# A change to a kernel

A Trainium2 kernel in raw Bass. Each change is traced through the code before it is run; then its result is given, and at the end why.

## The inputs

From the reference program:

~~~python
D_MODEL = 1024
BATCH = 1
SEQ = 512
DEPTH = 1
GRID_W = 64
N_MEM = 256
HEAD_DIM = 64
MIX_WIDTH = D_MODEL
POOL_WIDTH = MIX_WIDTH // 4
POOL_WINDOWS = (2, 4, 8, 16)
POOL_GROUP = POOL_WIDTH // len(POOL_WINDOWS)
MLSTM_WIDTH = MIX_WIDTH // 4
MLSTM_HEADS = MLSTM_WIDTH // HEAD_DIM
MLSTM_CHUNK = 128
MLSTM_CONV = 5
ATTN_Q_WIDTH = MIX_WIDTH // 2
ATTN_Q_HEADS = ATTN_Q_WIDTH // HEAD_DIM
ATTN_KV_HEADS = ATTN_Q_HEADS // 4
ATTN_KV_WIDTH = ATTN_KV_HEADS * HEAD_DIM
Q_BLOCK = 128
ROPE_THETA = 10000.0
IN_SPLITS = (POOL_WIDTH, MLSTM_WIDTH, MLSTM_WIDTH, MLSTM_WIDTH, MLSTM_WIDTH,
             2 * MLSTM_HEADS, 2 * MLSTM_HEADS, ATTN_Q_WIDTH, ATTN_KV_WIDTH, ATTN_KV_WIDTH)
IN_COLS = sum(IN_SPLITS)
CA_HEADS = 4
CA_WIDTH = D_MODEL // 2
CA_HEAD_DIM = CA_WIDTH // CA_HEADS
N_EXPERTS = 16
EC_CAPACITY_FACTOR = 2
D_FF_EXPERT = 2 * D_MODEL
EPS = 1e-6
F32 = jnp.float32
CTX_LEN = 256
MLA_HEADS = 8
MLA_NOPE = 64
MLA_ROPE = 32
MLA_V = 64
Q_LORA = 256
KV_LORA = 128
def setup_inputs(seed=0):
    out = dict(first_inputs(seed))
    for name, value in second_inputs(seed + 1).items():
        if name != "x":
            out[name + "_2"] = value
    return out
def setup_inputs(seed=0):
    import zlib
    import numpy as np
    out = dict(_drawn_inputs(seed))
    spreads = {}
    factors = {'mlstm_norm_g': 3.433,
     'q_norm_g': 8.0,
     'k_norm_g': 8.0,
     'norm_mem_g': 5.406,
     'ctx_2': 5.752,
     'b_mod_2': 8.0,
     'norm_g_2': 8.0,
     'g_cq_2': 8.0,
     'w_uq_2': 5.453,
     'g_ckv_2': 8.0,
     'rpb_2': 55.545}
    for name, (base, spread) in spreads.items():
        noise = np.random.default_rng([zlib.crc32(name.encode()), seed]).standard_normal(out[name].shape)
        drawn = base * np.exp(spread * noise) if base else spread * noise
        out[name] = jnp.asarray(drawn.astype(out[name].dtype))
    for name, factor in factors.items():
        out[name] = (out[name] * factor).astype(out[name].dtype)
    return out
~~~

## The kernel

This version passes the check below. Parts that the changes do not touch are left out, as marked.

~~~python
import math
from contextlib import ExitStack
import numpy as np
import concourse.bass as bass
from concourse import mybir
F32 = mybir.dt.float32
F32R = mybir.dt.float32r
ACT = mybir.ActivationFunctionType
ALU = mybir.AluOpType
AX = mybir.AxisListType.X
P = 128
D = 1024
KD = D // P
S = 512
T = S // P
N_MEM = 256
HD = 64
# ... lines 18 to 34 left out
NTOK = S + CTX
KT2 = NTOK // P
MLA_H, NOPE, ROPE = 8, 64, 32
QK_MLA = NOPE + ROPE
Q_LORA, KV_LORA = 256, 128
# ... lines 40 to 77 left out
class Banks:
# ... lines 79 to 83 left out
        self.next = 0
    def take(self, n):
        return [self.take_at(None) for _ in range(n)]
    def take_at(self, bank):
        if bank is None:
            bank = self.next
            self.next = (bank + 1) % NBANK
        g = self.used[bank] * NBANK + bank
        self.used[bank] += 1
        return g
    def last(self, bank):
        return (self.used[bank] - 1) * NBANK + bank
    def at(self, g):
        return self.psum[:, g % NBANK, :]
    def acquire(self, pe, g):
        if g >= NBANK:
            pe.wait_ge(self.free_sem[g % NBANK], g // NBANK)
    def filled(self, ins, g):
        ins.then_inc(self.full_sem[g % NBANK], 1)
    def full(self, eng, g):
        eng.wait_ge(self.full_sem[g % NBANK], g // NBANK + 1)
    def release(self, ins, g):
        ins.then_inc(self.free_sem[g % NBANK], 1)
    def drained(self, eng, g):
        eng.wait_ge(self.free_sem[g % NBANK], g // NBANK + 1)
def build(nc, a, out):
    ctx = ExitStack()
    pe, act, dve, pool, sp = nc.tensor, nc.scalar, nc.vector, nc.gpsimd, nc.sync
    with ctx:
        sems = {}
        def sem(name):
            if name not in sems:
                sems[name] = ctx.enter_context(nc.semaphore(name))
            return sems[name]
        def sb(name, cols, parts=P):
            return ctx.enter_context(nc.sbuf_tensor(name, [parts, cols], F32))
        psum = ctx.enter_context(nc.psum_tensor("psum", [P, NBANK, BANK], F32))
        B = Banks(nc, ctx, psum)
# ... lines 122 to 125 left out
        W = sb("work_area", 10304)
# ... lines 127 to 131 left out
        def rounded(name, o, *dims, base=ring_at):
            return nc.alloc_sbuf_tensor_at(name, [P, *dims], F32R, offset=base + 4 * o)
# ... lines 134 to 139 left out
        def sm(n, parts=P):
# ... lines 141 to 152 left out
        def slot(s):
            return ring[:, s * SLOT:(s + 1) * SLOT]
        ident = const[:, C_ID:C_ID + P]
# ... lines 156 to 168 left out
        g_cq_col, g_ckv_col = column["g_cq_2"], column["g_ckv_2"]
        stat = sm(64)
# ... lines 171 to 283 left out
        lora_hi = rounded("lora_hi", 7 * SLOT, KD, KV_LORA + ROPE + Q_LORA)
        part_hi = rounded("part_hi", 2 * SLOT, 4, KD, P)
        square_junk, dve_junk = slot(6)[:, 0:D], slot(6)[:, D:2 * D]
        g_row = slot(6)[:, 2048:2048 + D]
        oaT = cut(slot(6), 0, 4, S)
        kn_hi = rounded("kn_hi", 6 * SLOT + 2048, MLA_H // 2, NTOK)
        kn_lo = rounded("kn_lo", 6 * SLOT + 2048 + MLA_H // 2 * NTOK, MLA_H // 2, NTOK)
        kr_parts = rounded("kr_parts", 3072, NTOK, base=extra_at)
        qn_hi, qn_lo = rounded("qn_hi", 0, MLA_H // 2, S, base=hn_at), rounded("qn_lo", 2048, MLA_H // 2, S, base=hn_at)
# ... lines 293 to 299 stand in the diff
        uq = cut(W, 4096, 2, MLA_H * QK_MLA)
        ukv = cut(W, 5632, MLA_H, NOPE + HD)
        cq = cut(W, 6656, T, Q_LORA)
        cqT = cut(W, 7680, 2, S)
        rope2_t = [cut(W, 8704 + i * 128, MLA_H, 2, 8) for i in range(2)]
# ... lines 305 to 307 left out
        recip_mla, max_mla = extra[:, 2048:2048 + S], cut(extra, 2048 + S, T, 2 * ROPE)
# ... lines 309 to 332 left out
        def by_rows(v, lo=0, hi=GRID_H):
# ... lines 334 to 336 left out
        def copy(eng, o, i, scale=None, bias=None):
            if eng is act:
                kw = {}
                if scale is not None:
                    kw["scale"] = scale
                if bias is not None:
                    kw["bias"] = bias
                return act.activation(o, i, ACT.Identity, **kw)
            if scale is None and bias is None:
                return dve.tensor_copy(o, i)
            if scale is None:
                return dve.tensor_scalar(o, i, bias, None, ALU.add)
            if bias is None:
                return dve.tensor_scalar(o, i, scale, None, ALU.mult)
            return dve.tensor_scalar(o, i, scale, bias, ALU.mult, ALU.add)
# ... lines 352 to 402 left out
        def three_passes(g, o, w, x, weights_move=False):
            pairs = []
            for k in range(w[0].shape[1]):
                (wh, wl), (xh, xl) = ([half[:, k, :] for half in v] for v in (w, x))
# ... lines 407 to 412 stand in the diff
                pe.wait_ge(mark, t + 1)
                B.acquire(pe, g)
                for k in range(4):
                    ins = pe.transpose(B.at(g)[:, k * P:(k + 1) * P], src[:, t, (4 * half + k) * P:(4 * half + k + 1) * P], ident)
                B.filled(ins, g)
        def drain_tiles(eng, groups, dst, scale, bias=None):
            for i, g in enumerate(groups):
                t, half = i // 2, i % 2
                if (half == 0) == (eng is act):
# ... lines 422 to 426 left out
        def product(g, o, pairs):
            for i, (l, r) in enumerate(pairs):
                ins = pe.matmul(o, l, r, start=(i == 0), stop=(i == len(pairs) - 1))
            return ins
# ... lines 431 to 471 left out
        def attention(heads, width, q_at, k_at, v_at, dv, pbuf, ptbuf, o_out, step=1, late=True, turners=(act, dve), bias=None,
# ... lines 473 to 512 left out
            def scores_pe(first):
                pieces = [k_at(heads[units[u][0]][units[u][2]], units[u][1]) for u in range(first, first + step)]
                for s in range(len(pieces[0])):
                    for u in range(first, first + step):
# ... lines 517 to 519 left out
                        at, keys = pieces[u - first][s]
# ... lines 521 to 563 left out
            def take_turns(eng, u):
                n, q, j = u // T, u % T // nj, u % nj
                for m in range(banks_each):
                    piece = u * banks_each + m
                    if turner(piece) is eng:
# ... lines 569 to 572 left out
                        copy(eng, dst, turn_at(piece).rearrange("p (k q) -> p k q", k=per_turn)).then_inc(taken[eng], 1)
            def on_act():
                for kind, i in order:
                    if kind == "S":
                        act.wait_ge(maxed, maxed_before + i + 1)
                        p = pbuf[i % np_]
                        if bias is None:
                            if i >= np_:
                                act.wait_ge(turned, base[pe] + (i - np_ + 1) * banks_each)
                            act.activation(p, score_at(i), ACT.Exp, bias=neg_max(i), accum_out=sums(i)).then_inc(exped, 1)
                        else:
                            act.activation(p, p, ACT.Exp, scale=-1.0, bias=neg_max(i), accum_out=sums(i)).then_inc(exped, 1)
# ... lines 585 to 588 left out
            def on_dve():
# ... lines 590 to 597 left out
                for kind, i in order:
# ... lines 599 to 621 left out
                    else:
                        c, qt, _ = units[i * T]
# ... lines 624 to 632 left out
            def at(lo, hi):
                return lambda score: score[:, lo:hi]
# ... lines 635 to 711 left out
        def rest_of_w_out(lo, hi):
            for k in range(lo, hi):
                pool.wait_ge(in_rounded, out1_count["w", k])
                pool.tensor_tensor(w_out_lo[:, k, :], w_out[:, k, :], w_out_hi[:, k, :].bitcast(F32),
                                   ALU.subtract).then_inc(in_split, 1)
# ... lines 717 to 720 left out
        def rest_of_ymix(*chunks):
            for k in chunks:
                pool.wait_ge(in_rounded, out1_count["y", k])
                pool.tensor_tensor(ymix_lo[:, k, :], ymixT[:, k, :], ymix_hi[k].bitcast(F32), ALU.subtract).then_inc(in_split, 1)
# ... lines 725 to 731 left out
        def rest_of_in_parts(lo, hi):
            for i in range(lo, hi):
                b, c, n, o, _ = in_parts[i]
                pool.wait_ge(in_rounded, i + 1)
                pool.tensor_tensor(w_in_lo[b][:, :, c:c + n], w_in[b][:, :, c:c + n],
                                   w_hi[:, :, o:o + n].bitcast(F32), ALU.subtract).then_inc(in_split, 1)
        def in_part(i):
            b, c, n, o, _ = in_parts[i]
# ... lines 740 to 756 left out
        def hT_split_dve():
            dve.wait_ge(sem("hT_rounded"), 1)
            B.full(dve, g_gate[0])
            dve.tensor_tensor(hT_lo[:], hT, hT_hi[:].bitcast(F32), ALU.subtract).then_inc(hT_split, 1)
# ... lines 761 to 780 left out
        def project_act():
# ... lines 782 to 796 left out
            for i, g in enumerate(g_aq):
                half, t = i // T, i % T
# ... lines 799 to 811 left out
        def pool_dve():
# ... lines 813 to 822 left out
            for c, lo, hi, s in ((0, 0, 64, p1[0:64, 0, w]), (0, 64, 128, p2[64:128, 0, w]),
                                 (1, 0, 64, p3[0:64, w]), (1, 64, 128, p1[64:128, 1, w])):
                link(dve.tensor_tensor(d_pool[lo:hi, c, :], s, inv_n[lo:hi, c, :], ALU.mult))
                dve.tensor_tensor(d_pool[lo:hi, c, :], d_pool[lo:hi, c, :], upad[lo:hi, c, w],
                                  ALU.subtract).then_inc(sem("pooled"), 1)
# ... lines 828 to 852 left out
        def conv_act():
            for c in range(4):
                act.wait_ge(sem("conv"), c + 1)
                act.activation(qkT[:, c, :], qkT[:, c, :], ACT.Silu).then_inc(sem("qk_silu"), 1)
# ... lines 857 to 875 left out
        def gates_act():
            act.wait_ge(sem("neg_abs_f"), 1)
            act.activation(e_f, e_f, ACT.Exp).then_inc(sem("exp_ready"), 1)
# ... lines 879 to 897 left out
        def silu_c_act():
            B.drained(act, g_columns[0])
            for v, name in enumerate(("c_2", "c_ctx_2")):
                act.activation(mod_c[:, v, :], column[name], ACT.Silu).then_inc(sem("silu_c"), 1)
# ... lines 902 to 1094 left out
        def mlstm_mean_dve():
            dve.wait_ge(sem("ml_squares"), 1)
            link(dve.tensor_reduce(stat[:, 0:16].rearrange("p (t h) -> p t h", t=T), htmp, AX, ALU.add))
            dve.tensor_scalar(stat[:, 16:32], stat[:, 0:16], 1.0 / HD, EPS, ALU.mult, ALU.add).then_inc(sem("head_means"), 1)
        def mlstm_root_act():
            act.wait_ge(sem("head_means"), 2)
            act.activation(stat[:, 0:16], stat[:, 16:32], ACT.Sqrt).then_inc(sem("head_roots"), 1)
        def mlstm_recip_dve():
            dve.wait_ge(sem("head_roots"), 2)
            dve.reciprocal(stat[:, 16:32], stat[:, 0:16]).then_inc(sem("recip_ready"), 1)
# ... lines 1105 to 1170 left out
        half = lambda h: slice((h // 4) * HD, (h // 4 + 1) * HD)
# ... lines 1172 to 1222 left out
        def query_weights_dve():
            dve.wait_ge(sem("ca_wq_in"), 16)
            for k in range(KD):
                dve.wait_ge(in_rounded, WQ_ROUNDED + k + 1)
                dve.scalar_tensor_tensor(out=ca_wq_lo[:, k, :], in0=ca_wq[:, k, :], scalar=gain["norm_mem_g"][:, k:k + 1],
                                         in1=ca_wq_hi[:, k, :].bitcast(F32), op0=ALU.mult, op1=ALU.subtract).then_inc(hT_split, 1)
# ... lines 1229 to 1273 left out
        def ca_wo_pool():
            pool.wait_ge(in_rounded, CA_WO_ROUNDED)
            pool.tensor_tensor(ca_wo_lo[:], ca_wo, ca_wo_hi[:].bitcast(F32), ALU.subtract).then_inc(in_split, 1)
# ... lines 1277 to 1302 left out
        def route_pe():
# ... lines 1304 to 1306 left out
            for t in range(T):
                for gt in g_h3[2 * t:2 * t + 2]:
                    B.drained(pe, gt)
# ... lines 1310 to 1345 left out
        def route_act():
            B.drained(act, g_logit[0])
            act.activation(aff, aff, ACT.Exp).then_inc(sem("exp_ready"), 1)
# ... lines 1349 to 1357 left out
        def route_dve():
# ... lines 1359 to 1370 left out
            dve.tensor_tensor(aff, aff, stat[:, 40:44].unsqueeze(2).to_broadcast([P, T, N_EXP]), ALU.mult).then_inc(sem("aff"), 1)
# ... lines 1372 to 1491 left out
        def experts_act():
            with act.Fori(0, PAIRS) as p:
# ... lines 1494 to 1498 left out
                for e in range(2):
                    gu_done(act, p, e)
                    for b in range(2):
                        act.activation(silu_g[:, b, :], psum[:, b, :], ACT.Silu).then_inc(silu_ready, 1)
# ... lines 1503 to 1509 left out
        def experts_dve():
            link(dve.memset(stat[:, 0:1], 0.0))
            dve.memset(stat[:, 1:2], 0.0).then_inc(added, 1)
# ... lines 1513 to 1546 left out
        N_LORA = N_CKV + Q_LORA
# ... lines 1548 to 1550 left out
        BLOCK = dict(lora=0, kb=1, za=2, qb=3, zb=4, vb=5, g=6)
# ... lines 1552 to 1556 left out
        def block_view(b):
            n = columns_of(b)
            return blk[HOME[b]][:, 0:KD * n].rearrange("p (k c) -> p k c", k=KD)
        def block_lo(b):
            n = columns_of(b)
            return blk_lo[HOME[b]][:, 0:KD * n].rearrange("p (k c) -> p k c", k=KD)
        PLACE = (3, 2, 0, 1)
        at_place = lambda c: part_hi[:, PLACE[c]]
        parts = [(BLOCK["lora"], 0, N_LORA, lora_hi)]
        parts += [(BLOCK[n], c * P, P, at_place(c)) for n in ("za", "kb", "qb", "zb") for c in range(4)]
        parts += [(BLOCK["vb"], (PLACE[c] - 2) % 4 * P, P, at_place(c)) for c in range(4)]
# ... lines 1568 to 1573 stand in the diff
            if used is not None:
                B.full(act, used)
            act.activation(high[:], block_view(b)[:, :, c:c + n], ACT.Identity).then_inc(w_rounded, 1)
        def rest_of_parts(lo, hi):
# ... lines 1578 to 1589 stand in the diff
                before = [i for i in range(b) if HOME[i] == HOME[b]]
                if before:
                    B.full(sp, last_of_block[before[-1]])
                o = 0
                for c0, n in blocks[b]:
                    sp.dma_start(block_view(b)[:, :, o:o + n], w2[:, c0:c0 + n].rearrange("(k p) c -> p k c", p=P)
                                 ).then_inc(block_loaded[HOME[b]], 16)
                    o += n
        g_ckvc, g_kbc = B.take_at(ADD_BANKS[0]), [B.take_at(ADD_BANKS[1])]
        def keys_ctx_pe():
# ... lines 1600 to 1608 left out
            pe.wait_ge(block_loaded[HOME[BLOCK["kb"]]], loads_until(BLOCK["kb"]))
# ... lines 1610 to 1672 left out
        h2_rounded, h2_split = sem("h2_rounded"), sem("h2_split")
        def x2_split(eng):
            tile = lambda v, t: v[:, :, t * P:(t + 1) * P]
            for t in range(T + 1):
                if t < T:
                    drain_tiles(eng, g_x2[2 * t:2 * t + 2], tile(h2T, t), mod[:, KD:, 0], mod[:, 0:KD, 0])
                    if eng is act:
                        for g in g_x2[2 * t:2 * t + 2]:
                            B.drained(act, g)
                        act.activation(tile(h2_hi, t), tile(h2T, t), ACT.Identity).then_inc(h2_rounded, 1)
                        if t == 1:
                            round_part(PART["za"])
                if eng is dve and t >= 1:
                    dve.wait_ge(h2_rounded, t)
                    dve.tensor_tensor(tile(h2_lo, t - 1), tile(h2T, t - 1), tile(h2_hi, t - 1).bitcast(F32),
                                      ALU.subtract).then_inc(h2_split, 1)
        h2 = (h2_hi, h2_lo)
# ... lines 1690 to 1698 stand in the diff
            for t, g in enumerate(g_lora):
# ... lines 1700 to 1713 stand in the diff
                B.acquire(pe, groups[c])
                three_passes(groups[c], B.at(groups[c]), w, h2)
        norm_kv_act, norm_kv_dve = rms_rows(ckv[:, :, 0:KV_LORA], ckv[:, :, 0:KV_LORA], KT2, KV_LORA, sem("ckv_n"))
        norm_q_act, norm_q_dve = rms_rows(cq, cq, T, Q_LORA, sem("cq_n"))
        def mla_in_act():
            for c in range(1, 4):
                round_part(PART["za"] + c)
            for t, g in enumerate(g_lora):
                B.full(act, g)
                act.activation(cq[:, t, :], B.at(g)[:, N_CKV:N_LORA], ACT.Identity)
                B.release(copy(act, ckv[:, t, :], B.at(g)[:, 0:N_CKV]), g)
            for g in g_lora:
# ... lines 1726 to 1738 stand in the diff
            t0, t1 = (r[:, 0:n] for r in rope2_t)
            link(dve.tensor_tensor(t0, x1, sin, ALU.mult))
            link(dve.tensor_tensor(t1, x2, sin, ALU.mult))
            link(dve.tensor_tensor(x1, x1, cos, ALU.mult))
            link(dve.tensor_tensor(x2, x2, cos, ALU.mult))
            link(dve.tensor_tensor(x1, x1, t1, ALU.subtract))
            return dve.tensor_tensor(x2, x2, t0, ALU.add)
        cos2, sin2 = (const[:, c:c + 64].rearrange("p (t a f) -> p t a f", t=T, a=2) for c in (C_COS2, C_SIN2))
        def mla_in_dve():
            norm_kv_dve()
            kr = ckv[:, 0:T, KV_LORA:].rearrange("p t (a x f) -> p t a x f", a=2, x=2)
# ... lines 1750 to 1769 stand in the diff
                B.drained(pe, g)
            for i, g in enumerate(g_qr):
                B.acquire(pe, g)
                for t in (2 * i, 2 * i + 1):
                    ins = product(g, B.at(g)[:, t % 2 * 256:t % 2 * 256 + 256].rearrange("p (h c) -> p h c", h=MLA_H),
# ... lines 1775 to 1799 stand in the diff
                for j in range(2):
# ... lines 1801 to 1807 stand in the diff
                for t in range(T):
# ... lines 1809 to 1814 stand in the diff
            for c in range(2):
                for j in range(2):
                    h = 2 * i + j
# ... lines 1818 to 1832 stand in the diff
            act.activation(kr_parts[3 * ROPE:3 * ROPE + 1, :], ones[3 * ROPE:3 * ROPE + 1, 0:1].to_broadcast([1, NTOK]), ACT.Identity)
# ... lines 1834 to 1873 stand in the diff
                v = qr_parts[lo_rows, h, :]
                B.release(dve.tensor_tensor(v, B.at(g)[lo_rows, :], v.bitcast(F32), ALU.subtract), g)
        def mla_queries_dve(i):
            dve.wait_ge(h2_rounded, QN_ROUNDED[i])
            B.release(dve.tensor_tensor(qn_lo[:, i, :], B.at(g_qn[i]), qn_hi[:, i, :].bitcast(F32), ALU.subtract), g_qn[i])
        pairs2 = [(2 * i, 2 * i + 1) for i in range(4)]
        g_oa = [B.take_at(6) for c in range(MLA_PAIRS)]
        g_row_sums = [B.take_at(ROWS_BANK) for c in range(MLA_PAIRS)]
# ... lines 1882 to 1885 left out
        max_rows_taken = sem("at_taken_act")
        scored0, exped0, maxed0 = (units_before[n] for n in ("scored", "exped", "maxed"))
        turned0, taken0 = turns_before[pe], turns_before[act]
# ... lines 1889 to 1900 left out
        rows_of_head = lambda j: slice(j * NOPE, (j + 1) * NOPE)
        POOL_STEPS = 5
        def summed_at(i):
            c, kt = i // KT2, i % KT2
            return POOL_STEPS + c * (KT2 - 1) + max(kt, 1)
        def score_pair(i):
            return 0 if i > 3 * KT2 and i % 2 == 1 else 4
        def score_bank(i, j):
            return psum[:, score_pair(i) + j, :]
# ... lines 1910 to 1926 stand in the diff
                                    start=False, stop=True)
            ins.then_inc(scored, 1)
        def maxima_turn_pe(c):
            pe.wait_ge(maxed, maxed0 + (c + 1) * T)
            if c == 0:
                B.drained(pe, before_rows)
            if c >= 3:
                B.drained(pe, g_row_sums[c - 3])
            for qt in range(T):
                ins = pe.transpose(psum[0:2 * ROPE, ROWS_BANK, qt * P:(qt + 1) * P], max_mla[:, qt, :], ident)
            ins.then_inc(turned, 1)
        def exact_scores_pe(i):
            c, kt = i // KT2, i % KT2
            keys = slice(kt * P, (kt + 1) * P)
            if i == 0:
                for g in before_scores:
                    B.drained(pe, g)
            elif i < 3 * KT2 + 1:
# ... lines 1945 to 1956 stand in the diff
            ins.then_inc(scored, 1)
        def mla_values_pe(i):
            c, kt = i // KT2, i % KT2
            g = g_oa[c]
            if i == 0:
                for gv in g_va:
                    B.drained(pe, gv)
            if kt == 0:
# ... lines 1965 to 1970 left out
            if kt == KT2 - 1:
                B.filled(ins, g)
        def mla_sums_pe(c):
            pe.wait_ge(sem("pool_step"), summed_at(c * KT2 + KT2 - 1))
            pe.wait_ge(max_rows_taken, taken0 + min(c + 3, MLA_PAIRS))
            B.acquire(pe, g_row_sums[c])
            for j in range(2):
                ins = pe.matmul(psum[rows_of_head(j), ROWS_BANK, :], ones[:, 0:HD], pt_sums[c % 2][:, j, :],
# ... lines 1979 to 1998 stand in the diff
                    mla_sums_pe(c - 1)
            mla_values_pe(N_TILES - 1)
        def max_rows_act(c):
            act.wait_ge(turned, turned0 + c + 1)
            for j in range(2):
                row = 3 * ROPE
                ins = act.activation(qr_parts[row:row + 1, 2 * c + j, :], psum[j * ROPE:j * ROPE + 1, ROWS_BANK, :],
                                     ACT.Identity)
# ... lines 2007 to 2012 stand in the diff
                if i >= N_PT:
                    act.wait_ge(sem("pool_step"), summed_at(i - N_PT))
                first = score_pair(i)
                act.activation(pt_mla[i % N_PT], psum[:, first:first + 2, :], ACT.Exp).then_inc(exped, 1)
                if kt == T and c + 1 < MLA_PAIRS:
                    max_rows_act(c + 1)
                if i in (2, 7, 12, 14):
                    round_part(PART["kb"] + (2, 7, 12, 14).index(i))
        def rough_maxima_dve(c, qt):
            dve.wait_ge(scored, scored_at["rough", c, qt])
            v = flat_psum[:, 0:4 * BANK].rearrange("p (j k) -> p j k", j=2)[:, :, 0:NTOK]
            dve.tensor_reduce(max_mla[:, qt, 0::ROPE], v, AX, ALU.max, negate=True).then_inc(maxed, 1)
        def mla_out_dve(c):
            g = g_oa[c]
            B.full(dve, g)
            B.release(dve.tensor_tensor(oaT[:, c, :], B.at(g), oaT[:, c, :], ALU.mult), g)
        def mla_divide_dve(c):
            g = g_row_sums[c]
            B.full(dve, g)
            B.drained(dve, g_oa[c])
            link(dve.reciprocal(recip_mla, B.at(g)))
            B.release(dve.tensor_tensor(oaT[:, c, :], oaT[:, c, :], recip_mla, ALU.mult), g)
# ... lines 2035 to 2042 stand in the diff
                if c + 1 < MLA_PAIRS:
                    for qt in range(T):
# ... lines 2045 to 2047 left out
            mla_out_dve(MLA_PAIRS - 1)
            mla_divide_dve(MLA_PAIRS - 1)
# ... lines 2050 to 2060 left out
        B.next = 4
# ... lines 2062 to 2064 left out
        def na_in_pe():
# ... lines 2066 to 2070 left out
            for i, g in enumerate(g_vb):
                half, t = i // T, i % T
                for n in (2 * half, 2 * half + 1):
                    part(PART["vb"] + n)
                high = part_hi[:, 2 - 2 * half:4 - 2 * half].rearrange("p q k c -> p k q c")
# ... lines 2076 to 2078 left out
        def na_in_drain(eng):
# ... lines 2080 to 2096 left out
            for i, g in enumerate(g_vb):
                half, t = i // T, i % T
                drain(eng, g, vb[:, t, 256 * half:256 * (half + 1)], B.at(g)[:, 0:256])
# ... lines 2100 to 2103 left out
        def na_keys(h, qt):
            keys = lambda t: kbT[odd(h), h // 2, t * P:(t + 1) * P]
# ... lines 2106 to 2137 left out
        out_parts = [(oaT, oa_hi[:], oa_lo[:], None, g_na_end), (obT[:, :, 0:S], ob_hi[:], ob_lo[:][:, :, 0:S], (sem("ob_wrapped"), 1), g_na_end)]
# ... lines 2139 to 2161 left out
        def round_out_part(i):
            whole, high, low, landed, used = out_parts[i]
# ... lines 2164 to 2167 left out
            act.activation(high, whole, ACT.Identity).then_inc(out_rounded, 1)
        def rest_of_out_parts(lo, hi):
            for i in range(lo, hi):
                whole, high, low, landed, used = out_parts[i]
                pool.wait_ge(out_rounded, i + 1)
                pool.tensor_tensor(low, whole, high.bitcast(F32), ALU.subtract).then_inc(out_split, 1)
        def y_pe():
# ... lines 2175 to 2189 left out
            for k in range(KD):
                pe.wait_ge(out_split, OUT_W[k] + 1)
                pe.wait_ge(sem("yT_split"), k + 1)
                for n, g in enumerate(first):
                    last = out3_passes(g, 0, n, k)
                    if k == KD - 1:
                        B.filled(last, g)
            for i, g in enumerate(g_out3[2:], 2):
                B.acquire(pe, g)
                for k in range(KD):
                    last = out3_passes(g, i // 2, i % 2, k)
                B.filled(last, g)
        def out3_passes(g, t, n, k):
            t, n = slice(t * P, (t + 1) * P), slice(n * BANK, (n + 1) * BANK)
            wh, wl = (v[k // 4][:, k % 4, n] for v in (w_out2_hi, w_out2_lo))
# ... lines 2205 to 2262 left out
        def rest_of_y(j):
            dve.wait_ge(sem("yT_rounded"), j + 1)
            dve.tensor_tensor(yT_lo[:, j, :], yT[:, j, :], yT_hi[:, j, :].bitcast(F32), ALU.subtract).then_inc(sem("yT_split"), 1)
# ... lines 2266 to 2382 left out
        def second_loads():
# ... lines 2384 to 2387 left out
            sp.dma_start(g_row, row_of(a["final_norm_g"], D)).then_inc(sem("g_row_in"), 16)
            sp.wait_ge(slot_free[5], 3 * PAIRS)
            load_blocks(BLOCK["za"], BLOCK["za"] + 1)
# ... lines 2391 to 2396 stand in the diff
            for w in range(NA_KC):
                first = NA_KC - 1 - w
                for e, lo, n in ((0, 0, 2 * NA_KC), (1, w // 8 * NA_KC, NA_KC)):
# ... lines 2400 to 2414 left out
        def _(_):
# ... lines 2416 to 2423 left out
        def _(_):
# ... lines 2425 to 2439 left out
            mlstm_norm_pool()
            rest_of_ymix(4, 5, 6, 2, 3, 7)
            ca_wo_pool()
# ... lines 2443 to 2449 stand in the diff
            rest_of_parts(PART["qb"], PART["g"] + 8)
            rest_of_out_parts(0, 1)
            rest_of_parts(PART["g"] + 8, PART["g"] + 12)
            rest_of_out_parts(1, 2)
            rest_of_parts(PART["g"] + 12, len(parts))
            rest_of_out_parts(2, len(out_parts))
        @block.tensor
        def _(_):
# ... lines 2458 to 2487 left out
        def _(_):
# ... lines 2489 to 2536 left out
        def _(_):
# ... lines 2538 to 2594 left out
~~~

## The check

Each version is built for the chip and then run in the instruction-level simulator with its race detector on. The run must end, and the outputs must be finite and agree with the reference within bounds. A version can fail by a data race, a semaphore race, a deadlock, NaN or inf, wrong values, a read of memory that it has not written, or a refusal by the build. The simulator fills memory that was never written with NaN and refuses most reads of bytes that still belong to an earlier tile.

## Change 1, to the kernel above

~~~diff
--- before.py
+++ after.py
@@ -293,7 +293,7 @@
         qr_parts = rounded("qr_parts", 5 * SLOT, MLA_H, S)
         kr_copies = hn_flat[:, 3072:3072 + KT2 * 3 * ROPE].rearrange("p (t i c) -> p t i c", t=KT2, i=3)
         q_rope = cut(hn_flat, 2048, T, MLA_H, ROPE)
-        q_copies = slot(2)[:, 0:T * MLA_H * 3 * ROPE].rearrange("p (t h i c) -> p t h i c", t=T, h=MLA_H, i=3)
+        q_copies = slot(0)[:, 0:T * MLA_H * 3 * ROPE].rearrange("p (t h i c) -> p t h i c", t=T, h=MLA_H, i=3)
         ckv = cut(extra, 2048, KT2, KV_LORA + ROPE)
         va = cut(W, 0, KT2, MLA_H * HD)
         ckvT = W[:, 3072:3840]
@@ -407,6 +407,13 @@
                 for a_, b_ in ((wh, xh), (wh, xl), (wl, xh)):
                     pairs.append((b_, a_) if weights_move else (a_, b_))
             B.filled(product(g, o, pairs), g)
+        def some_passes(g, w, x, ks):
+            for k in ks:
+                (wh, wl), (xh, xl) = ([half[:, k, :] for half in v] for v in (w, x))
+                for n, (a_, b_) in enumerate(((wh, xh), (wh, xl), (wl, xh))):
+                    ins = pe.matmul(B.at(g), a_, b_, start=(k == 0 and n == 0), stop=(k == KD - 1 and n == 2))
+            if ks[-1] == KD - 1:
+                B.filled(ins, g)
         def turn_tiles(groups, src, mark, tiles=range(T)):
             for t, half in ((t, half) for t in tiles for half in range(2)):
                 g = groups[2 * t + half]
@@ -1568,6 +1575,10 @@
         parts += [(BLOCK["g"] + b, c * P, P, at_place(c)) for b in range(4) for c in range(4)]
         PART = dict(lora=0, za=1, kb=5, qb=9, zb=13, vb=17, g=21)
         w_rounded, w_split = sem("w_rounded"), sem("w_split")
+        za_last_lo = rounded("za_last_lo", 3072, KD, P)
+        def low_part(i):
+            b, c, n, _ = parts[i]
+            return za_last_lo[:] if i == PART["za"] + 3 else block_lo(b)[:, :, c:c + n]
         def round_part(i, used=None):
             b, c, n, high = parts[i]
             act.wait_ge(block_loaded[HOME[b]], loads_until(b))
@@ -1578,12 +1589,12 @@
             for i in range(lo, hi):
                 b, c, n, high = parts[i]
                 pool.wait_ge(w_rounded, i + 1)
-                pool.tensor_tensor(block_lo(b)[:, :, c:c + n], block_view(b)[:, :, c:c + n],
+                pool.tensor_tensor(low_part(i), block_view(b)[:, :, c:c + n],
                                    high[:].bitcast(F32), ALU.subtract).then_inc(w_split, 1)
         def part(i):
             b, c, n, high = parts[i]
             pe.wait_ge(w_split, i + 1)
-            return high, block_lo(b)[:, :, c:c + n]
+            return high, low_part(i)
         last_of_block = {}
         def load_blocks(lo, hi):
             for b in range(lo, hi):
@@ -1690,9 +1701,25 @@
         def tokens(t):
             return [v[:, :, t * P:(t + 1) * P] for v in h2]
         g_lora = B.take(T)
-        g_za = B.take(3)
+        g_za = B.take(2)
         g_cqT = B.take(2)
+        g_ckvT = B.take(2)
+        g_krT = B.take(2)
         g_za += B.take(1)
+        B.next = 4
+        g_qr = B.take(2)
+        g_va = B.take(4)
+        g_kn = B.take(MLA_H)
+        g_qn = B.take(3)
+        B.next = 0
+        g_qrT = B.take(MLA_H)
+        MLA_PAIRS, N_TILES = MLA_H // 2, MLA_H // 2 * KT2
+        ROWS_BANK = 7
+        before_maxima, before_rows = [B.last(b) for b in range(4)], B.last(ROWS_BANK)
+        g_za.append(B.take_at(4))
+        g_va += [B.take_at(6), B.take_at(5)]
+        before_scores = [B.last(b) for b in (4, 5)]
+        g_qn.append(B.take_at(6))
         last_of_block.update({BLOCK["lora"]: g_lora[-1], BLOCK["za"]: g_za[-1]})
         def mla_in_pe():
             w = part(PART["lora"])
@@ -1700,14 +1727,32 @@
                 pe.wait_ge(h2_split, t + 1)
                 B.acquire(pe, g)
                 three_passes(g, B.at(g)[:, 0:N_LORA], w, tokens(t), weights_move=True)
-            channels_pe("za", g_za, range(3))
+            channels_pe("za", g_za, range(2))
             pe.wait_ge(sem("cq_n"), T)
             for c, g in enumerate(g_cqT):
                 B.acquire(pe, g)
                 for t in range(T):
                     ins = pe.transpose(B.at(g)[:, t * P:(t + 1) * P], cq[:, t, c * P:(c + 1) * P], ident)
                 B.filled(ins, g)
-            channels_pe("za", g_za, (3,))
+            pe.wait_ge(sem("ckv_n"), KT2)
+            for i, g in enumerate(g_ckvT):
+                B.acquire(pe, g)
+                for t in range(T * i, min(T * i + T, KT2)):
+                    ins = pe.transpose(B.at(g)[:, (t % T) * P:(t % T + 1) * P], ckv[:, t, 0:KV_LORA], ident)
+                B.filled(ins, g)
+            pe.wait_ge(sem("kr"), 1)
+            for i, g in enumerate(g_krT):
+                B.acquire(pe, g)
+                for t in range(T * i, min(T * i + T, KT2)):
+                    ins = pe.transpose(B.at(g)[0:3 * ROPE, (t % T) * P:(t % T + 1) * P],
+                                       kr_copies[:, t].rearrange("p i c -> p (i c)"), ident)
+                B.filled(ins, g)
+            za_pe(2, (0, 1, 2))
+        def za_pe(c, ks):
+            w = part(PART["za"] + c)
+            if ks[0] == 0:
+                B.acquire(pe, g_za[c])
+            some_passes(g_za[c], w, h2, ks)
         def channels_pe(name, groups, chunks=range(4)):
             for c in chunks:
                 w = part(PART[name] + c)
@@ -1726,13 +1771,14 @@
                 B.drained(act, g)
             norm_kv_act(junk=cut(hn_flat, 1024, KT2, KV_LORA))
             norm_q_act(junk=cut(hn_flat, 2048, T, Q_LORA))
-            for c, g in enumerate(g_za):
-                if c == 3:
-                    for i, gt in enumerate(g_cqT):
-                        B.full(act, gt)
-                        B.release(copy(act, cqT[:, i, :], B.at(gt), g_cq_col[:, i:i + 1]), gt)
-                B.full(act, g)
-                B.release(act.activation(oaT[:, c, :], B.at(g), ACT.Silu), g)
+            za_act(0)
+            za_act(1)
+            for i, gt in enumerate(g_cqT):
+                B.full(act, gt)
+                B.release(copy(act, cqT[:, i, :], B.at(gt), g_cq_col[:, i:i + 1]), gt)
+        def za_act(c):
+            B.full(act, g_za[c])
+            B.release(act.activation(oaT[:, c, :], B.at(g_za[c]), ACT.Silu), g_za[c])
         def rotate_halves(v, cos, sin, done=None):
             x1, x2 = v[:, :, :, 0, :], v[:, :, :, 1, :]
             n = v.shape[1]
@@ -1750,20 +1796,7 @@
             link(rotate_halves(kr, cos2, sin2))
             dve.tensor_copy(kr_copies, ckv[:, :, KV_LORA:].unsqueeze(2).to_broadcast([P, KT2, 3, ROPE])).then_inc(sem("kr"), 1)
             norm_q_dve()
-        B.next = 3
-        g_qr = B.take(2)
-        g_ckvT = B.take(2)
-        g_krT = B.take(2)
-        g_va = B.take(KT2)
-        g_kn = B.take(MLA_H)
-        g_qn = B.take(1)
-        g_qrT = B.take(MLA_H)
         KEY_SEGS = ((0, S), (S, NTOK))
-        MLA_PAIRS, N_TILES = MLA_H // 2, MLA_H // 2 * KT2
-        ROWS_BANK = 7
-        before_maxima, before_rows = [B.last(b) for b in range(4)], B.last(ROWS_BANK)
-        g_qn += [B.take_at(b) for b in (4, 5, 6)]
-        before_scores = [B.last(b) for b in (4, 5)]
         def mla_up_pe():
             pe.wait_ge(sem("up_in"), 16 * 2)
             for g in g_cqT:
@@ -1775,25 +1808,11 @@
                                   [(cqT[:, c, t * P:(t + 1) * P], uq[:, c, :].rearrange("p (h c) -> p h c", h=MLA_H)[:, :, NOPE:])
                                    for c in range(2)])
                 B.filled(ins, g)
-            pe.wait_ge(sem("ckv_n"), KT2)
-            for i, g in enumerate(g_ckvT):
-                B.acquire(pe, g)
-                for t in range(T * i, min(T * i + T, KT2)):
-                    ins = pe.transpose(B.at(g)[:, (t % T) * P:(t % T + 1) * P], ckv[:, t, 0:KV_LORA], ident)
-                B.filled(ins, g)
-            pe.wait_ge(sem("kr"), 1)
-            for i, g in enumerate(g_krT):
-                B.acquire(pe, g)
-                for t in range(T * i, min(T * i + T, KT2)):
-                    ins = pe.transpose(B.at(g)[0:3 * ROPE, (t % T) * P:(t % T + 1) * P],
-                                       kr_copies[:, t].rearrange("p i c -> p (i c)"), ident)
-                B.filled(ins, g)
+            za_pe(2, (3, 4, 5, 6, 7))
             for g in g_ckvT:
                 B.drained(pe, g)
-            for t, g in enumerate(g_va):
-                B.acquire(pe, g)
-                B.filled(product(g, B.at(g).rearrange("p (h d) -> p h d", h=MLA_H),
-                                 [(ckvT[:, t * P:(t + 1) * P], ukv[:, :, NOPE:])]), g)
+            for t in range(4):
+                mla_token_values_pe(t)
             for i, g in enumerate(g_kn):
                 (lo, hi) = KEY_SEGS[i % 2]
                 B.acquire(pe, g)
@@ -1801,7 +1820,9 @@
                     ins = pe.matmul(B.at(g)[j * NOPE:(j + 1) * NOPE, 0:hi - lo], ukv[:, i // 2 * 2 + j, 0:NOPE], ckvT[:, lo:hi],
                                     start=True, stop=True, skip_group_check=True)
                 B.filled(ins, g)
-            mla_queries_pe(0)
+            for i in range(3):
+                mla_queries_pe(i)
+            part(PART["za"] + 3)
             pe.wait_ge(sem("q_rot"), T)
             for h, g in enumerate(g_qrT):
                 B.acquire(pe, g)
@@ -1809,6 +1830,10 @@
                     ins = pe.transpose(B.at(g)[0:3 * ROPE, t * P:(t + 1) * P],
                                        q_copies[:, t, h].rearrange("p i c -> p (i c)"), ident)
                 B.filled(ins, g)
+        def mla_token_values_pe(t):
+            g = g_va[t]
+            B.acquire(pe, g)
+            B.filled(product(g, B.at(g).rearrange("p (h d) -> p h d", h=MLA_H), [(ckvT[:, t * P:(t + 1) * P], ukv[:, :, NOPE:])]), g)
         def mla_queries_pe(i):
             g = g_qn[i]
             B.acquire(pe, g)
@@ -1818,15 +1843,12 @@
                     ins = pe.matmul(B.at(g)[j * NOPE:(j + 1) * NOPE, :], uq[:, c, h * QK_MLA:h * QK_MLA + NOPE], cqT[:, c, :],
                                     start=(c == 0), stop=(c == 1), skip_group_check=True)
             B.filled(ins, g)
-        KR, KN, QN, QR = T, T + 2, T + 2 + MLA_H, T + 3 + MLA_H
-        QN_ROUNDED = [QN + 1] + [QR + MLA_H + i for i in (1, 2, 3)]
+        KR, KN, QN, QR = T, T + 2, T + 2 + MLA_H, T + 5 + MLA_H
+        QN_ROUNDED = [QN + 1, QN + 2, QN + 3, QR + MLA_H + 1]
         def kn_of(v, i):
             lo, hi = KEY_SEGS[i % 2]
             return v[:, i // 2, lo:hi]
         def mla_up_act():
-            for i, g in enumerate(g_qr):
-                B.full(act, g)
-                B.release(copy(act, q_rope[:, 2 * i:2 * i + 2].rearrange("p t h c -> p (t h c)"), B.at(g)), g)
             for g, (lo, hi) in zip(g_ckvT, KEY_SEGS):
                 B.full(act, g)
                 B.release(copy(act, ckvT[:, lo:hi], B.at(g)[:, 0:hi - lo], g_ckv_col), g)
@@ -1834,40 +1856,50 @@
             for g, (lo, hi) in zip(g_krT, KEY_SEGS):
                 B.full(act, g)
                 act.activation(kr_parts[0:3 * ROPE, lo:hi], B.at(g)[0:3 * ROPE, 0:hi - lo], ACT.Identity).then_inc(h2_rounded, 1)
-            for t, g in enumerate(g_va):
+            for i, g in enumerate(g_qr):
                 B.full(act, g)
-                B.release(copy(act, va[:, t, :], B.at(g)), g)
+                B.release(copy(act, q_rope[:, 2 * i:2 * i + 2].rearrange("p t h c -> p (t h c)"), B.at(g)), g)
+            za_act(2)
+            for t in range(4):
+                mla_token_values_act(t)
             for i, g in enumerate(g_kn):
                 B.full(act, g)
                 v = kn_of(kn_hi, i)
                 act.activation(v, B.at(g)[:, 0:v.shape[1]], ACT.Identity).then_inc(h2_rounded, 1)
-            mla_queries_act(0)
+            for i in range(3):
+                mla_queries_act(i)
             for h, g in enumerate(g_qrT):
                 B.full(act, g)
                 act.activation(qr_parts[0:3 * ROPE, h, :], B.at(g)[0:3 * ROPE, :], ACT.Identity).then_inc(h2_rounded, 1)
-            for i in range(1, MLA_PAIRS):
-                mla_queries_act(i)
+            za_act(3)
+            act.activation(stat[:, 62:63], ident[:, 0:1], ACT.Exp)
+            for t in (4, 5):
+                mla_token_values_act(t)
+        def mla_token_values_act(t):
+            B.full(act, g_va[t])
+            B.release(copy(act, va[:, t, :], B.at(g_va[t])), g_va[t])
         def mla_queries_act(i):
             B.full(act, g_qn[i])
             act.activation(qn_hi[:, i, :], B.at(g_qn[i]), ACT.Identity).then_inc(h2_rounded, 1)
         def mla_up_dve():
+            lo_rows = slice(ROPE, 2 * ROPE)
+            for i, (g, (lo, hi)) in enumerate(zip(g_krT, KEY_SEGS)):
+                dve.wait_ge(h2_rounded, KR + i + 1)
+                v = kr_parts[lo_rows, lo:hi]
+                B.release(dve.tensor_tensor(v, B.at(g)[lo_rows, 0:hi - lo], v.bitcast(F32), ALU.subtract), g)
+            dve.memset(max_mla, 0.0)
             for t in range(T):
                 B.drained(dve, g_qr[t // 2])
                 v = q_rope[:, t].rearrange("p h (a x f) -> p h a x f", a=2, x=2)
                 c, s = (r[:, t].unsqueeze(1).to_broadcast([P, MLA_H, 2, 8]) for r in (cos2, sin2))
                 link(rotate_halves(v, c, s))
                 dve.tensor_copy(q_copies[:, t], q_rope[:, t].unsqueeze(2).to_broadcast([P, MLA_H, 3, ROPE])).then_inc(sem("q_rot"), 1)
-            lo_rows = slice(ROPE, 2 * ROPE)
-            for i, (g, (lo, hi)) in enumerate(zip(g_krT, KEY_SEGS)):
-                dve.wait_ge(h2_rounded, KR + i + 1)
-                v = kr_parts[lo_rows, lo:hi]
-                B.release(dve.tensor_tensor(v, B.at(g)[lo_rows, 0:hi - lo], v.bitcast(F32), ALU.subtract), g)
-            dve.memset(max_mla, 0.0)
             for i, g in enumerate(g_kn):
                 dve.wait_ge(h2_rounded, KN + i + 1)
                 v, high = kn_of(kn_lo, i), kn_of(kn_hi, i)
                 B.release(dve.tensor_tensor(v, B.at(g)[:, 0:v.shape[1]], high.bitcast(F32), ALU.subtract), g)
-            mla_queries_dve(0)
+            for i in range(3):
+                mla_queries_dve(i)
             lo_rows = slice(2 * ROPE, 3 * ROPE)
             for h, g in enumerate(g_qrT):
                 dve.wait_ge(h2_rounded, QR + h + 1)
@@ -1910,17 +1942,18 @@
         def rough_scores_pe(c, qt):
             q = slice(qt * P, (qt + 1) * P)
             if (c, qt) == (0, 0):
-                for g in (*before_maxima, *g_krT, *g_kn, g_qn[0], *g_qrT):
+                for g in (*before_maxima, *g_krT, *g_kn, *g_qn[0:3], *g_qrT):
                     B.drained(pe, g)
             else:
                 pe.wait_ge(maxed, maxed0 + c * T + qt)
-            if (c, qt) == (1, 0):
-                for g in g_qn[1:]:
-                    B.drained(pe, g)
+            if (c, qt) == (MLA_PAIRS - 1, 0):
+                B.drained(pe, g_qn[-1])
             for lo, hi in KEY_SEGS:
                 for j in range(2):
                     r = rows_of_head(j)
                     pe.matmul(rough_at(j)[:, lo:hi], qn_hi[r, c, q], kn_hi[r, c, lo:hi], start=True, stop=False)
+        def rough_rotary_pe(c, qt):
+            q = slice(qt * P, (qt + 1) * P)
             for j in range(2):
                 for lo, hi in KEY_SEGS:
                     ins = pe.matmul(rough_at(j)[:, lo:hi], qr_parts[0:3 * ROPE, 2 * c + j, q], kr_parts[0:3 * ROPE, lo:hi],
@@ -1945,12 +1978,15 @@
                 pe.wait_ge(exped, exped0 + i)
             else:
                 pe.wait_ge(exped, exped0 + i - 1)
-            if kt == 0:
-                pe.wait_ge(max_rows_taken, taken0 + c + 1)
             for n, (k, q) in enumerate(((kn_hi, qn_hi), (kn_lo, qn_hi), (kn_hi, qn_lo))):
                 for j in range(2):
                     r = rows_of_head(j)
                     pe.matmul(score_bank(i, j), k[r, c, keys], q[r, c, :], start=(n == 0), stop=False)
+        def exact_rotary_pe(i):
+            c, kt = i // KT2, i % KT2
+            keys = slice(kt * P, (kt + 1) * P)
+            if kt == 0:
+                pe.wait_ge(max_rows_taken, taken0 + c + 1)
             for j in range(2):
                 ins = pe.matmul(score_bank(i, j), kr_parts[0:3 * ROPE + 1, keys], qr_parts[0:3 * ROPE + 1, 2 * c + j, :],
                                 start=False, stop=True)
@@ -1979,20 +2015,27 @@
                                 start=True, stop=True, skip_group_check=True)
             B.filled(ins, g_row_sums[c])
         def mla_pe():
-            for qt in range(T - 1):
+            for qt in range(T):
                 rough_scores_pe(0, qt)
-                if qt < T - 2:
-                    mla_queries_pe(qt + 1)
-            rough_scores_pe(0, T - 1)
+                rough_rotary_pe(0, qt)
+                if qt < T - 1:
+                    za_pe(3, ((0, 1, 2), (3, 4, 5), (6, 7))[qt])
+                else:
+                    for t in (4, 5):
+                        mla_token_values_pe(t)
+            maxima_turn_pe(0)
             mla_queries_pe(MLA_PAIRS - 1)
-            maxima_turn_pe(0)
             for i in range(N_TILES):
                 c, kt = i // KT2, i % KT2
+                rough = kt < T and c + 1 < MLA_PAIRS
                 exact_scores_pe(i)
+                if rough:
+                    rough_scores_pe(c + 1, kt)
+                exact_rotary_pe(i)
+                if rough:
+                    rough_rotary_pe(c + 1, kt)
                 if i >= 1:
                     mla_values_pe(i - 1)
-                if kt < T and c + 1 < MLA_PAIRS:
-                    rough_scores_pe(c + 1, kt)
                 if kt == T and c + 1 < MLA_PAIRS:
                     maxima_turn_pe(c + 1)
                 if kt == KT2 - 1 and c >= 1:
@@ -2007,6 +2050,7 @@
             ins.then_inc(max_rows_taken, 1)
         def mla_act():
             max_rows_act(0)
+            mla_queries_act(MLA_PAIRS - 1)
             for i in range(N_TILES):
                 c, kt = i // KT2, i % KT2
                 act.wait_ge(scored, scored_at["exact", c, kt])
@@ -2035,8 +2079,7 @@
         def mla_dve():
             for qt in range(T):
                 rough_maxima_dve(0, qt)
-                if qt > 0:
-                    mla_queries_dve(qt)
+            mla_queries_dve(MLA_PAIRS - 1)
             for c in range(MLA_PAIRS):
                 if c >= 1:
                     mla_out_dve(c - 1)
@@ -2391,6 +2434,7 @@
             sp.wait_ge(added, 2 * T * PAIRS + 1)
             sp.dma_start(uq, a["w_uq_2"][0].rearrange("(k p) c -> p k c", p=P)).then_inc(sem("up_in"), 16)
             sp.dma_start(ukv, a["w_ukv_2"][0].rearrange("p (h c) -> p h c", h=MLA_H)).then_inc(sem("up_in"), 16)
+            B.full(sp, g_za[-1])
             load_blocks(BLOCK["qb"], BLOCK["qb"] + 1)
             B.full(sp, g_mla_end)
             sp.wait_ge(sem("na_cells"), 16 * N_CELLS)
@@ -2443,7 +2487,9 @@
             two_norms_pool()
             B.full(pool, g_ckvc)
             rest_of_parts(0, 1)
-            rest_of_parts(1, PART["kb"])
+            rest_of_parts(1, PART["za"] + 3)
+            B.full(pool, g_lora[-1])
+            rest_of_parts(PART["za"] + 3, PART["kb"])
             for c in range(MLA_PAIRS):
                 mla_sums_pool(c)
                 rest_of_parts(PART["kb"] + c, PART["kb"] + c + 1)
~~~

### Trace

1. The diff, hunk by hunk.
 - `q_copies` moves from `slot(2)` to `slot(0)`: 4*8*96 = 3072 columns.
 - `some_passes` is new: an accumulation over K split into pieces.
 - `za_last_lo` is new: 8*128 = 1024 F32R columns at ring column 3072. `low_part` sends za part 3 there.
 - Bank numbers are allotted in a new order. `g_za` takes two, then one, then `take_at(4)`. `g_va` takes four, then banks 6 and 5. `g_qn` takes three, then bank 6.
 - `mla_in_pe` gains the `ckvT` and `krT` transposes and a first piece of za 2.
 - `mla_up_pe`, `mla_up_act` and `mla_up_dve` are reordered, with `QR` and `QN_ROUNDED` renumbered.
 - Rough and exact scores are split into body and rotary halves and interleaved.
 - `mla_pe` carries za 3 and values 4, 5. ACT gains an `Exp` into `stat[:, 62:63]`.
 - SP waits for `g_za[-1]` before loading qb. Pool waits for `g_lora[-1]` before za part 3.

2. `q_copies` and `part_hi`. `part_hi` is four places of 1024 columns at slot 2. `PLACE = (3, 2, 0, 1)` puts za 2 in place 0 and za 3 in place 1. The old `q_copies` covered places 0 to 2. Since za 2 and 3 are now multiplied late, that address would be hit; the move removes the overlap. In slot 0, `q_copies` takes columns 0 to 3071 and `za_last_lo` 3072 to 4095, so they do not meet.

3. Can an earlier user of slot 0 still be live? `HOME` and `blk` are left out. The pool's `B.full(pool, g_lora[-1])` orders `za_last_lo` after the last lora product on PE. DVE writes `q_copies` after `B.drained(dve, g_qr[...])`, whose products PE issues after lora; the Trainium skill says matmuls start and complete in program order. Can qb's DMA land too early? `B.full(sp, g_za[-1])` fires after PE's za 3, which follows the `g_qrT` transposes that read `q_copies`. Both readers are covered.

4. `qr_parts` at slot 5. ACT now writes it while za 3 is still outstanding. PE does `part(PART["za"] + 3)`, which waits `w_split` up to that part, before the `g_qrT` transposes. ACT writes `qr_parts` only after those fill. Pool's read of the za block is therefore finished, and part 2's low half was consumed by `za_pe(2, (3, 4, 5, 6, 7))` before that. Part 3's low half is in its own tensor.

5. The long-open group. `za_pe(2, (0, 1, 2))` starts za 2 with k = 0, n = 0 and stops at k = 7, n = 2, when `B.filled` runs. Only `g_qr`, banks 4 and 5, is acquired between the pieces. With `B.next` = s at `g_lora`, za 2 is on bank (s + 12) mod 8. Does `g_qr` demand that bank? Only for s = 0 or 1, where PE would wait on itself. The value of s is set in left-out lines. With s = 6, for instance, lora takes 6,7,0,1, za 2,3, cqT 4,5, ckvT 6,7, krT 0,1 and za 2 takes 2; then `g_qr` on 4,5 reuses the cqT banks that PE already waits to be drained. Nothing printed shows a clash.

6. Banks afterwards: qr 4,5; va 6,7,0,1; kn 2,3,4,5,6,7,0,1; qn 2,3,4; qrT 0 to 7. Each acquisition wants the preceding user released. kn[2] on bank 4 wants qr[0], copied by ACT before kn. kn[4] on 6 wants va[0], likewise. qn[0..2] want kn[0..2], released by DVE before it reaches qn. qrT[2] wants qn[0], released by DVE before its qrT loop. The tail is bank 4 qrT[4] then za 3; bank 6 qrT[6], va 4, qn 3, then `g_oa`; bank 5 qrT[5], va 5. PE issues them in those orders.

7. `h2_rounded` counts, T = 4. ACT increments 4 times in `x2_split`, then krT 2 (5, 6), kn 8 (7 to 14), qn 3 (15 to 17), qrT 8 (18 to 25), qn 3 (26). `KR` = 4, `KN` = 6, `QN` = 14, `QR` = 17, and `QN_ROUNDED` = [15, 16, 17, 26]. All agree.

8. Overlaid bytes. `max_mla` lies at extra 2560 to 2815, inside `ckv` (2048 to 3007). The memset now comes before the query rotation, but it still follows the waits for krT's rounding at 5 and 6; PE had transposed `ckv` before krT, so it follows the last read. `qn_lo` for i = 0 and 1 covers `q_rope`, and i = 2 and 3 lie over `kr_copies`, 576 columns from 3072. DVE's last read of `q_rope` comes before its release of kn[0], which PE waits for at `g_qn[0]` on bank 2; ACT rounds that group after its fill, and DVE waits for that rounding at 15 before it writes `qn_lo`; `kr_copies` was read by the krT transposes behind those waits. Closed.

9. Removed order: kb's rounding reuses places 0 and 1 at i = 12 and 14. `round_part` itself has no PE wait when `used` is None. ACT has passed `B.full(act, g_za[2])` and `g_za[3]` before entering `mla_act`, so both readers ended.

10. `mla_pe` start. Rough 0 drains qrT, `g_qn[0:3]` and kn, then writes banks 0 to 3. za 3 on 4 proceeds in pieces (0,1,2), (3,4,5), (6,7) after qt 0, 1, 2. At qt 3 come va 4 and 5. `maxima_turn_pe(0)` waits four maxima, then query 3 waits for va 4's release. ACT's order is za 3, Exp, va 4, va 5, `max_rows_act(0)`, query 3; DVE's is four maxima, then query 3. No cycle. `before_scores` is now za 3 and va 5, both drained before exact tile 0 on banks 4 and 5.

11. Interleaving. At i = 0, exact bodies open 4 and 5, rough (1, 0) opens 0 to 3, then exact rotary closes and increments `scored`, then rough rotary does. The increment order is still exact before rough. The middle trip i = 8 is the same. The last rough comes at i = 15 (c = 2, kt = 3), while pair 0 serves exact only for odd i above 18, so open groups never share a bank. The moved `max_rows_taken` wait for c is met by a turn issued at kt = 4 of the preceding pair, before it. Query 3 is drained at rough (3, 0), which precedes its first use.

12. Operands: Pool subtracts SBUF to SBUF, and `some_passes` writes one 512-column bank. The dummy `Exp` reads `ident`, already loaded, and writes one finite column of the 64-column `stat`.

13. Weighing: the riskiest new access is the reuse of slot 0 by `q_copies` and `za_last_lo`, closed by `B.full(pool, g_lora[-1])` and `B.full(sp, g_za[-1])`. The hidden starting bank leaves a small doubt about a deadlock. The forecast is a pass.

Verdict before the run: it passes the check (chance of passing: 80 in 100).

### Result

The version passed the check. It also gave the right result on a Trainium2 chip.

## Why change 1 passed

A near version failed with a data race:

~~~text
RaceCondition: Single-core race (core 0)
WRITE(za_last_lo_88) without proper synchronization with prior op READ(block_lo0_49) which is PE instruction #3855, but this WRITE is only synchronized with PE instructions through #3831.
Prior Instruction I-3409 :  PE Matmult out=[dt.float32@psum_set+3584:[[4096, 128], [1, 416]]] in=[dt.float32r@block_lo0_49_set+2912:[[4096, 128], [1, 416]], dt.float32r@h2_hi_69_set+3584:[[4096, 128], [1, 128]]] start_tensor_calc=False stop_tensor_calc=True tile_size=(128, 128) tile_position=(0, 0)  update:S[bank_full7]++1
[cut]
~~~

From that version to this one:

~~~diff
--- before.py
+++ after.py
@@ -2488,5 +2488,7 @@
             B.full(pool, g_ckvc)
             rest_of_parts(0, 1)
-            rest_of_parts(1, PART["kb"])
+            rest_of_parts(1, PART["za"] + 3)
+            B.full(pool, g_lora[-1])
+            rest_of_parts(PART["za"] + 3, PART["kb"])
             for c in range(MLA_PAIRS):
                 mla_sums_pool(c)
~~~

The riskiest place is the new `za_last_lo`, 1024 columns from ring column 3072. It shares bytes with `block_lo0`, the lora low half. The addresses of `block_lo0` are left out, but the message reports the clash.

Pool's subtraction waits only for `w_rounded`, and ACT rounds za 3 in `mla_in_act` before its first `B.full(act, g)` on `g_lora`. That count therefore says nothing about PE having finished lora. The line `B.full(pool, g_lora[-1])` does. PE runs the lora products in tile order, and the Trainium skill's TensorE page says matmuls start and complete in program order, so the last group's fill covers all four.

The near version differs only by this wait and the split of `rest_of_parts` that makes room for it. Its message names the pair: the write of `za_last_lo_88` against a PE read of `block_lo0_49`. The read is 416 columns at 2912 = 7*416, with `h2_hi` at 3584 = 7*512, and fills bank 7: the closing matmul of `g_lora[0]`. The write was ordered only through #3831, and the read is #3855. The rule, two accesses that nothing orders, comes from the message.

The later reuse of the qb home is held by `B.full(sp, g_za[-1])`; a version without it is not run.

The trace in hindsight. The forecast was right, and step 3 decided it: it named `B.full(pool, g_lora[-1])` as the line that orders `za_last_lo` after lora, and the near version's race confirms it. Steps 3, 4 and 5 leaned on left-out lines: `HOME`, the block addresses and the starting bank. The near message settles the bank: `g_lora[0]` fills bank 7, so s = 7 and za 2 lies on (7 + 12) mod 8 = 3, clear of `g_qr` on 4 and 5. The pass also settles the doubt about deadlock. The recounted marks of step 7 (15, 16, 17, 26) and the last rough tile of step 11 (i = 15) hold.

To carry over, for a low half that moves to a new tensor laid over another block's bytes: check that its writer is ordered after the last PE read of those bytes; a wait for the rounding of its own input does not show that when ACT rounds before anything has put it behind that read.
